# A change to a kernel

A Trainium2 kernel in Tile. Each change is traced through the code before it is run; then its result is given, and at the end why.

## The inputs

From the reference program:

~~~python
D_MODEL = 1024
BATCH = 1
SEQ = 1024
DEPTH = 1
N_MEM = 256
EPS = 1e-6
MIX_WIDTH = D_MODEL
ATTN_WIDTH = MIX_WIDTH // 2
ATTN_HEAD_DIM = 64
ATTN_Q_HEADS = ATTN_WIDTH // ATTN_HEAD_DIM
ATTN_KV_HEADS = ATTN_Q_HEADS // 4
ATTN_KV_WIDTH = ATTN_KV_HEADS * ATTN_HEAD_DIM
WINDOW = 128
BLOCK = 128
HGRN_WIDTH = MIX_WIDTH - ATTN_WIDTH
HGRN_VAL_DIM = 128
HGRN_HEADS = HGRN_WIDTH // HGRN_VAL_DIM
HGRN_KEY_DIM = 128
HGRN_FDIM = HGRN_HEADS * HGRN_KEY_DIM
CHUNK = 64
IN_SPLITS = (ATTN_WIDTH, ATTN_KV_WIDTH, ATTN_KV_WIDTH, HGRN_FDIM, HGRN_FDIM, HGRN_WIDTH, HGRN_WIDTH)
IN_PROJ_WIDTH = sum(IN_SPLITS)
CA_HEADS = 4
CA_HEAD_DIM = D_MODEL // CA_HEADS
CA_WIDTH = CA_HEADS * CA_HEAD_DIM
D_FF = 2816
CONV_WIDTH = 3
kernel_name = "hybrid_swa_sink_hgrn2_memxattn_convffn"
_first_inputs = setup_inputs
_narrow_inputs = setup_inputs
~~~

The reference program's inputs, by name, type and shape:

~~~text
x: float32 [1, 1024, 1024]
mem: float32 [1, 256, 1024]
mix_pre_norm: float32 [1, 1024]
w_in: float32 [1, 1024, 2816]
attn_sinks: float32 [1, 8]
hgrn_lb_logits: float32 [2, 512]
hgrn_out_norm: float32 [1, 128]
w_out: float32 [1, 1024, 1024]
mix_post_norm: float32 [1, 1024]
ca_pre_norm: float32 [1, 1024]
mem_norm: float32 [1, 1024]
ca_wq: float32 [1, 1024, 1024]
ca_wk: float32 [1, 1024, 1024]
ca_wv: float32 [1, 1024, 1024]
ca_wo: float32 [1, 1024, 1024]
ca_post_norm: float32 [1, 1024]
ffn_pre_norm: float32 [1, 1024]
ffn_w_up: float32 [1, 1024, 5632]
ffn_conv_w: float32 [1, 3, 5632]
ffn_conv_b: float32 [1, 5632]
ffn_w_down: float32 [1, 2816, 1024]
ffn_post_norm: float32 [1, 1024]
~~~

## The kernel

This version passes the check below.

~~~python
from contextlib import ExitStack
import numpy as np
import concourse.bass as bass
import concourse.tile as tile
from concourse import mybir
from concourse._compat import with_exitstack
F32 = mybir.dt.float32
F32R = mybir.dt.float32r
U8 = mybir.dt.uint8
AF = mybir.ActivationFunctionType
ALU = mybir.AluOpType
AX = mybir.AxisListType
PSUM = bass.MemoryType.PSUM
DRAM = bass.MemoryType.DRAM
P = 128
T = 1024
D = 1024
NM = 256
NB = T // P
KD = D // P
DFF = 2816
NF = DFF // P
EPS = 1e-6
NEG = -1e30
LEVELS = (1, 2, 4, 8, 16)
SWA_WAIT = 3
LEV_WAIT = 2
C_QA, C_KA, C_VA, C_QH, C_FH, C_IH, C_GH = 0, 512, 640, 768, 1280, 1792, 2304
@with_exitstack
def tile_layer(ctx: ExitStack, tc: tile.TileContext, a: dict, out: bass.AP):
    nc = tc.nc
    pe, act, dve, pool, sp = nc.tensor, nc.scalar, nc.vector, nc.gpsimd, nc.sync
    cpool = ctx.enter_context(tc.tile_pool(name="cpool", bufs=1))
    up = ctx.enter_context(tc.tile_pool(name="up", bufs=44))
    hs = ctx.enter_context(tc.tile_pool(name="hs", bufs=3))
    hh = ctx.enter_context(tc.tile_pool(name="hh", bufs=4))
    st = ctx.enter_context(tc.tile_pool(name="st", bufs=4))
    pj_pool = ctx.enter_context(tc.tile_pool(name="pj", bufs=2, space=PSUM))
    sm_pool = ctx.enter_context(tc.tile_pool(name="sm", bufs=4, space=PSUM))
    dram = ctx.enter_context(tc.tile_pool(name="dram", bufs=1, space=DRAM))
    count = [0]
    def nm(s):
        count[0] += 1
        return f"{s}_{count[0]}"
    def U(s, shape=(P, 1024), dt=F32):
        return up.tile(list(shape), dt, tag="u", name=nm(s))
    def HS(s, shape=(P, 1024), dt=F32):
        return hs.tile(list(shape), dt, tag="hs", name=nm(s))
    def HH(s, shape=(P, 1024), dt=F32):
        return hh.tile(list(shape), dt, tag="hh", name=nm(s))
    def ST(s, n):
        return st.tile([P, n], F32, tag=f"{s}{n}", name=nm(s))
    def PJ(s, shape=(P, 1024)):
        return pj_pool.tile(list(shape), F32, tag="pj", name=nm(s))
    def SM(s, shape=(P, 512)):
        return sm_pool.tile(list(shape), F32, tag="sm", name=nm(s))
    def split(src, hi, lo, eng=dve):
        act.copy(hi, src)
        eng.tensor_tensor(lo, src, hi.bitcast(F32), op=ALU.subtract)
    def split_u(src, s, shape=(P, 1024), eng=dve):
        hi, lo = U(s + "h", shape, F32R), U(s + "l", shape, F32R)
        split(src, hi, lo, eng)
        return hi, lo
    def rstd(ss, n=1, eps=EPS):
        r = ST("rstd", n)
        pool.tensor_scalar(r, ss, eps, None, op0=ALU.add)
        pool.tensor_tensor(r, r, mhalf[:, :n], op=ALU.pow)
        return r
    def mean_sq(src, junk):
        ss = ST("ss", 1)
        act.activation(junk, src, AF.Square, scale=1.0 / 32, accum_out=ss)
        return ss
    def bcast_row(v, s, alloc):
        t = alloc(s)
        sp.dma_start(t, v.rearrange("(a n) -> a n", a=1).to_broadcast([P, D]))
        return t
    late = tc.keep_in_program_order
    ident = cpool.tile([P, P], F32, name="ident")
    dve.memset(ident, 0.0)
    pool.affine_select(out=ident, in_=ident, compare_op=ALU.not_equal, fill=1.0,
                       base=0, pattern=[[-1, P]], channel_multiplier=1)
    mhalf = cpool.tile([P, 8], F32, name="mhalf")
    dve.memset(mhalf, -0.5)
    def load_x(tb, alloc):
        t = alloc("x")
        sp.dma_start(t, a["x"][tb * P:(tb + 1) * P, :])
        return t
    def tok_norm(xt, wrow, h):
        r = rstd(mean_sq(xt, h if h is not xt else U("sq")))
        dve.scalar_tensor_tensor(h, xt, r[:, 0:1], wrow, op0=ALU.mult, op1=ALU.mult)
        return h
    def new_half(s):
        return [(U(s + "h", (P, 2, 512), F32R), U(s + "l", (P, 2, 512), F32R)) for _ in range(4)]
    def turn_block(h, dst, b):
        c = slice(b * P, (b + 1) * P)
        for g in range(2):
            ps = SM("tp", (P, 4, P))
            for i in range(4):
                ft = g * 4 + i
                pe.transpose(ps[:, i, :], h[:, ft * P:(ft + 1) * P], ident)
            for i in range(2):
                act.copy(dst[2 * g + i][0][:, :, c], ps[:, 2 * i:2 * i + 2, :])
            for i in range(2):
                hi, lo = dst[2 * g + i]
                dve.tensor_tensor(lo[:, :, c], ps[:, 2 * i:2 * i + 2, :], hi[:, :, c].bitcast(F32), op=ALU.subtract)
    w_in, w_out, w_up, w_dn = a["w_in"], a["w_out"], a["ffn_w_up"], a["ffn_w_down"]
    def cols(w, *cs):
        return ("cols", [(w, c, n) for c, n in cs])
    def rows(w, *rs):
        return ("rows", [(w, r, n) for r, n in rs])
    order = [cols(w_in, (C_KA, P)), ("wide", [(w_in, C_VA, P), (w_in, C_IH, P)])]
    for j in range(4):
        order.append(cols(w_in, (C_QA + 64 * j, 64), (C_QA + 256 + 64 * j, 64)))
        if j == 1:
            order.append(("wide", [(w_in, C_IH + P, 2 * P)]))
        if j == 3:
            order.append(cols(w_in, (C_IH + 3 * P, P)))
        order += [cols(w_in, (c + P * j, P)) for c in (C_GH, C_QH, C_FH)]
    order += [cols(a["ca_wk"], (P * i, P)) for i in range(KD)]
    for k in range(KD):
        order.append(cols(a["ca_wv"], (P * k, P)))
        order.append(rows(w_out, (64 * k, 64), (256 + 64 * k, 64)) if k < 4 else rows(w_out, (P * k, P)))
    order += [cols(a["ca_wq"], (P * i, P)) for i in range(KD)]
    order += [rows(a["ca_wo"], (P * k, P)) for k in range(KD)]
    loaded, ready, taken, cap = [], [], [0], [len(order)]
    n_cq = len(order) - 2 * KD
    cap[0] = n_cq
    def load_next():
        kind, arg = order[len(loaded)]
        if kind == "rows":
            t, o = (HS if arg[0][0] is a["ca_wo"] else U)("w"), 0
            for w, r, n in arg:
                sp.dma_start(t[o:o + n], w[r:r + n, :])
                o += n
        elif kind == "cols":
            t, o = U("w", (P, KD, P)), 0
            for w, c, n in arg:
                sp.dma_start(t[:, :, o:o + n], w[:, c:c + n].rearrange("(k p) n -> p k n", p=P))
                o += n
        elif kind == "wide":
            t = [U("w", (P, 4, 256)) for _ in range(2)]
            for i in range(2):
                o = 0
                for w, c, n in arg:
                    sp.dma_start(t[i][:, :, o:o + n], w[512 * i:512 * i + 512, c:c + n]
                                 .rearrange("(k p) n -> p k n", p=P))
                    o += n
        loaded.append(t)
    def ahead(la, sa):
        while len(loaded) < min(taken[0] + la, cap[0]):
            load_next()
        while len(ready) < min(taken[0] + sa, cap[0]):
            n = len(ready)
            t, (kind, arg) = loaded[n], order[n]
            loaded[n] = None
            if kind == "wide":
                t = [split_u(t[i], "w", (P, 4, 256)) for i in range(2)]
            else:
                t = split_u(t, "w", (P, KD, P) if kind == "cols" else (P, 1024),
                            pool if n == 0 or arg[0][0] is a["ca_wo"] and n % 2 else dve)
            ready.append(t)
    def weight(la=3, sa=1):
        taken[0] += 1
        ahead(la, 0)
        ahead(0, sa)
        r = ready[taken[0] - 1]
        ready[taken[0] - 1] = None
        return r
    lanes = [[], []]
    def tick():
        for lane in lanes:
            if lane:
                try:
                    next(lane[0])
                except StopIteration:
                    lane.pop(0)
    def drain():
        while any(lanes):
            tick()
    def feat_part(ps, wp, hts, t0, n):
        whi, wlo = wp
        half, c = t0 // 512, t0 % 512
        m = 0
        for k in range(KD):
            hhi, hlo = hts[half][k // 2]
            for l, r in ((whi, hhi), (whi, hlo), (wlo, hhi)):
                pe.matmul(ps[:, t0:t0 + n], l[:, k, :], r[:, k % 2, c:c + n],
                          start=(m == 0), stop=(m == 23))
                m += 1
    def feat(ps, wp, hts):
        whi, wlo = wp
        for k in range(KD):
            for j, (l, sel) in enumerate(((whi, 0), (whi, 1), (wlo, 0))):
                for half in range(2):
                    pe.matmul(ps[:, half * 512:(half + 1) * 512], l[:, k, :],
                              hts[half][k // 2][sel][:, k % 2, :],
                              start=(k == 0 and j == 0), stop=(k == KD - 1 and j == 2))
            tick()
    def to_tokens(src, s):
        dst = U(s, (P, NB, P))
        ps = PJ("tt", (P, NB, P))
        for b in range(NB):
            pe.transpose(ps[:, b, :], src[:, b * P:(b + 1) * P], ident)
        act.copy(dst, ps)
        return dst
    def wide_block(ps, wp, hts, tb):
        half, c = tb // 4, (tb % 4) * P
        m = 0
        for k in range(KD):
            hhi, hlo = hts[half][k // 2]
            whi, wlo = wp[k // 4]
            for l, r in ((hhi, whi), (hhi, wlo), (hlo, whi)):
                pe.matmul(ps[:, tb % 4, :], l[:, k % 2, c:c + P], r[:, k % 4, :],
                          start=(m == 0), stop=(m == 23))
                m += 1
            if k % 4 == 3:
                tick()
    hT = [new_half("hT"), new_half("hT")]
    xs = [load_x(0, U)]
    wrow = bcast_row(a["mix_pre_norm"], "wmix", U)
    xs += [load_x(1, U)]
    load_next()
    xs += [load_x(tb, U) for tb in range(2, 4)]
    load_next()
    xs += [load_x(tb, U) for tb in range(4, 8)]
    ps_k = PJ("pk")
    va, vh0 = U("va", (P, NB, P)), U("vh", (P, NB, P))
    for tb in range(2):
        tok_norm(xs[tb], wrow, xs[tb])
    for q in range(4):
        if q == 0:
            first = [weight(2, 0)]
        for tb in (2 * q, 2 * q + 1):
            turn_block(xs[tb], hT[tb // 4], tb % 4)
        if q == 0:
            first.append(weight(3, 0))
        if q < 3:
            for tb in (2 * q + 2, 2 * q + 3):
                tok_norm(xs[tb], wrow, xs[tb])
        else:
            ahead(3, 1)
        feat_part(ps_k, first[0], hT, q * 256, 256)
        if q % 2 == 0:
            ps_v = PJ("pv", (P, 4, 256))
        for tb in (2 * q, 2 * q + 1):
            wide_block(ps_v, first[1], hT, tb)
        if q % 2 == 1:
            act.copy(va[:, 2 * q - 2:2 * q + 2, :], ps_v[:, :, :P])
            act.copy(vh0[:, 2 * q - 2:2 * q + 2, :], ps_v[:, :, P:])
    ka = U("ka")
    act.copy(ka, ps_k)
    pv1 = HH("pv1", (P, 2, P))
    par = cpool.tile([P, 192], F32, name="par")
    late(sp.dma_start(pv1[0:1, 0, :], a["hgrn_out_norm"].rearrange("(r n) -> r n", n=P)))
    late(sp.dma_start(pv1[1:9, 0, :], a["hgrn_lb_logits"].rearrange("l (r n) -> (l r) n", n=P)))
    late(sp.dma_start(pv1[9:53, 0, :], a["ffn_conv_b"].rearrange("(r n) -> r n", n=P)))
    late(sp.dma_start(pv1[53:97, 0, :], a["ffn_conv_w"][0].rearrange("(r n) -> r n", n=P)))
    late(sp.dma_start(pv1[0:44, 1, :], a["ffn_conv_w"][1].rearrange("(r n) -> r n", n=P)))
    late(sp.dma_start(pv1[44:88, 1, :], a["ffn_conv_w"][2].rearrange("(r n) -> r n", n=P)))
    pst = SM("pst")
    pe.transpose(pst[:, 0:97], pv1[:97, 0, :], ident[:97, :97])
    pe.transpose(pst[:, 97:185], pv1[:88, 1, :], ident[:88, :88])
    late(dve.tensor_copy(par[:, :185], pst[:, :185]))
    for i in range(3):
        c = 53 + 44 * i + NF
        dve.tensor_scalar(par[:, c + 1:c + NF], par[:, c + 1:c + NF], -1.0, None, op0=ALU.mult)
    onw = cpool.tile([P, 1], F32, name="onw")
    dve.tensor_scalar(onw, par[:, 0:1], float(P ** 0.5), None, op0=ALU.mult)
    def conv_b(j):
        return par[:, 9 + j:10 + j]
    def conv_w(i, j):
        c = 53 + 44 * i + j
        return par[:, c:c + 1]
    lbm = cpool.tile([P, 4], F32, name="lbm")
    lb = cpool.tile([P, 4], F32, name="lb")
    omlb = cpool.tile([P, 4], F32, name="omlb")
    ksc = cpool.tile([P, 4], F32, name="ksc")
    e0 = cpool.tile([P, 8], F32, name="e0")
    dve.tensor_tensor(lbm, par[:, 1:5], par[:, 5:9], op=ALU.max)
    dve.tensor_tensor(e0[:, 0:4], par[:, 1:5], lbm, op=ALU.subtract)
    dve.tensor_tensor(e0[:, 4:8], par[:, 5:9], lbm, op=ALU.subtract)
    act.activation(e0, e0, AF.Exp)
    dve.tensor_tensor(lbm, e0[:, 0:4], e0[:, 4:8], op=ALU.add)
    dve.reciprocal(lbm, lbm)
    dve.tensor_tensor(lb, e0[:, 0:4], lbm, op=ALU.mult)
    dve.tensor_tensor(omlb, e0[:, 4:8], lbm, op=ALU.mult)
    dve.tensor_scalar(ksc, omlb, float(P ** -0.5), None, op0=ALU.mult)
    sink = cpool.tile([P, 8], F32, name="sink")
    late(sp.dma_start(sink, a["attn_sinks"].rearrange("(a n) -> a n", a=1).to_broadcast([P, 8])))
    cst = HH("cst")
    swam = cst[:, :2 * P]
    late(sp.dma_start(swam, a["swa_mask"]))
    lvm = cpool.tile([P, 6, 32], U8, name="lvm")
    lvf = HS("lvf", (P, 6, 32))
    late(sp.dma_start(lvf, a["lev_mask"]))
    late(dve.tensor_copy(lvm, lvf))
    AT = U("AT", (P, NB, P))
    late(pool.memset(AT, 0.0))
    Ad = cst[:, 2 * P:4 * P].rearrange("p (n t) -> p n t", t=32)
    late(pool.memset(Ad, 0.0))
    HEADS = (slice(0, 64), slice(64, P))
    def head_split(src, s, lo):
        hi = [U(s + "s", (P, 1024), F32R) for _ in range(2)]
        for h, r in enumerate(HEADS):
            act.copy(hi[h][r], src[r])
            dve.tensor_tensor(lo[h][r], src[r], hi[h][r].bitcast(F32), op=ALU.subtract)
        return hi
    kal = [U("kal", (P, 1024), F32R) for _ in range(2)]
    kah = head_split(ka, "ka", kal)
    for t in (kah, kal):
        for h, r in enumerate(HEADS):
            sp.dma_start(t[h][HEADS[1 - h]].bitcast(F32), t[h][r].bitcast(F32))
    def q_split(src):
        lo = U("qal", (P, 1024), F32R)
        hi = head_split(src, "qa", [lo, lo])
        for h, r in enumerate(HEADS):
            sp.dma_start(hi[h][HEADS[1 - h]].bitcast(F32), lo[r].bitcast(F32))
        return hi
    mT = [None] * 8
    def swa(j, q):
        for g in range(2):
            s = [HS("s", (P, 2, 2, 2 * P)) for _ in range(2)]
            mx = ST("mx", 8)
            for i in range(2):
                pss = [SM("s", (P, 2, 2 * P)) for _ in range(2)]
                first = g == 0 and i == 0
                for b in range(2):
                    n = g * 4 + 2 * i + b
                    lo = P if n == 0 else 0
                    qc, kc = slice(n * P, (n + 1) * P), slice((n - 1) * P + lo, (n + 1) * P)
                    for h in range(2):
                        pe.matmul(pss[h][:, b, lo:], q[h][:, qc], kah[h][:, kc], start=True, stop=False)
                        pe.matmul(pss[h][:, b, lo:], q[h][:, qc], kal[h][:, kc], start=False, stop=True)
                if first:
                    pool.memset(s[i][:, 0, :, :P], NEG)
                for h in range(2):
                    if first:
                        parts = ((0, 1, P), (1, 2, 0))
                    else:
                        parts = ((0, 2, 0),)
                    for b0, b1, lo in parts:
                        dve.scalar_tensor_tensor(
                            s[i][:, b0:b1, h, lo:], pss[h][:, b0:b1, lo:], 0.125,
                            swam[:, lo:].rearrange("p (a k) -> p a k", a=1)
                            .to_broadcast([P, b1 - b0, 2 * P - lo]),
                            op0=ALU.mult, op1=ALU.add)
                yield
            for i in range(2):
                dve.tensor_reduce(mx[:, 4 * i:4 * i + 4], s[i], axis=AX.X, op=ALU.max)
            sk = sink[:, j:j + 5:4].rearrange("p (a k) -> p a k", a=1).to_broadcast([P, 4, 2])
            mx3 = mx.rearrange("p (a k) -> p a k", k=2)
            dve.tensor_tensor(mx3, mx3, sk, op=ALU.max)
            nmx = ST("nmx", 8)
            dve.tensor_scalar(nmx, mx, -1.0, None, op0=ALU.mult)
            es = ST("es", 8)
            dve.tensor_tensor(es.rearrange("p (a k) -> p a k", k=2), sk,
                              mx3, op=ALU.subtract)
            act.activation(es, es, AF.Exp)
            sm = ST("sum", 8)
            for b in range(4):
                for h in range(2):
                    c = 2 * b + h
                    t = s[b // 2][:, b % 2, h]
                    act.activation(t, t, AF.Exp, bias=nmx[:, c:c + 1], accum_out=sm[:, c:c + 1])
            dve.tensor_tensor(sm, sm, es, op=ALU.add)
            ri = ST("ri", 8)
            dve.reciprocal(ri, sm)
            for b in range(4):
                t = s[b // 2][:, b % 2]
                dve.tensor_tensor(t, t, ri[:, 2 * b:2 * b + 2].rearrange("p (a k) -> p a k", k=1)
                                   .to_broadcast([P, 2, 2 * P]), op=ALU.mult)
            for _ in range(SWA_WAIT):
                yield
            po = SM("po", (P, 4, P))
            for b in range(4):
                n = g * 4 + b
                kbs = (1,) if n == 0 else (0, 1)
                pt = SM("pt", (P, 2, 2, P))
                ptt = HS("ptt", (P, 2, 2, P))
                for h in range(2):
                    for kb in kbs:
                        pe.transpose(pt[:, h, kb, :], s[b // 2][:, b % 2, h, kb * P:(kb + 1) * P], ident)
                act.copy(ptt[:, :, kbs[0]:, :], pt[:, :, kbs[0]:, :])
                yield
                for h in range(2):
                    r = slice(64 * h, 64 * h + 64)
                    for kb in kbs:
                        pe.matmul(po[r, b, :], va[:, n - 1 + kb, r], ptt[:, h, kb, :],
                                  start=(kb == kbs[0]), stop=(kb == 1))
            act.copy(mT[j][:, g * 512:(g + 1) * 512], po)
    def hgrn(j, f, qP, kS, v):
        Tt = HH("Tt")
        def v3(t, h):
            return t.rearrange("p (n w h) -> p n w h", w=2, h=h)
        for li, h in enumerate((0,) + LEVELS):
            ps = SM("lv", (P, NB, 32))
            for c in range(NB):
                for b in range(4):
                    o = c * P + b * 32
                    pe.matmul(ps[b * 32:(b + 1) * 32, c, :], kS[:, o:o + 32], qP[:, o:o + 32],
                              start=True, stop=True, tile_position=(0, b * 32))
            dve.copy_predicated(Ad, lvm[:, li:li + 1, :].to_broadcast([P, NB, 32]), ps)
            if h == 0:
                dve.tensor_tensor(qP, qP, f, op=ALU.mult)
                tot, off = f, 0
            else:
                tot, off = merge(qP, kS, tot, Tt, off, h)
            for _ in range(LEV_WAIT):
                yield
        for b in range(4):
            pool.tensor_copy(AT[b * 32:(b + 1) * 32, :, b * 32:(b + 1) * 32],
                             Ad[b * 32:(b + 1) * 32])
        ps = SM("lv", (P, NB, 32))
        for c in range(NB):
            for b in (0, 2):
                o = c * P + b * 32
                pe.matmul(ps[b * 32:(b + 1) * 32, c, :], kS[:, o:o + 32], qP[:, o + 32:o + 64],
                          start=True, stop=True, tile_position=(0, b * 32))
        for b in (0, 2):
            act.copy(AT[b * 32:(b + 1) * 32, :, b * 32 + 32:b * 32 + 64], ps[b * 32:(b + 1) * 32])
        tot, off = merge(qP, kS, tot, Tt, off, 32)
        for _ in range(LEV_WAIT):
            yield
        ps = SM("lv", (P, NB, 64))
        for c in range(NB):
            o = c * P
            pe.matmul(ps[:64, c, :], kS[:, o:o + 64], qP[:, o + 64:o + P], start=True, stop=True)
        act.copy(AT[:64, :, 64:], ps[:64])
        tot, off = merge(qP, kS, tot, Tt, off, 64)
        for _ in range(LEV_WAIT):
            yield
        S = HH("S", (P, NB, P))
        kT = HH("kT", (P, NB, P))
        for g in range(2):
            ps = SM("kt", (P, 4, P))
            for b in range(4):
                c = g * 4 + b
                if c < NB - 1:
                    pe.transpose(ps[:, b, :], kS[:, c * P:(c + 1) * P], ident)
            e = 4 if g == 0 else 3
            act.copy(kT[:, g * 4:g * 4 + e, :], ps[:, :e])
            yield
        for g in range(2):
            ps = SM("ds", (P, 4, P))
            for b in range(4):
                c = g * 4 + b
                if c == NB - 1:
                    break
                pe.matmul(ps[:, b, :], kT[:, c, :], v[:, c, :], start=True, stop=True)
                if c == 0:
                    dve.tensor_copy(S[:, 1, :], ps[:, b, :])
                else:
                    dve.scalar_tensor_tensor(S[:, c + 1, :], S[:, c, :], Tt[:, off + c:off + c + 1],
                                             ps[:, b, :], op0=ALU.mult, op1=ALU.add)
            yield
        ons = []
        for g in range(2):
            po = SM("o", (P, 4, P))
            ss = ST("oss", 4)
            for b in range(4):
                c = g * 4 + b
                pe.matmul(po[:, b, :], AT[:, c, :], v[:, c, :], start=True, stop=(c == 0))
                if c > 0:
                    pe.matmul(po[:, b, :], qP[:, c * P:(c + 1) * P], S[:, c, :], start=False, stop=True)
            on = HH("on", (P, 4, P))
            for b in range(4):
                act.activation(on[:, b, :], po[:, b, :], AF.Square, accum_out=ss[:, b:b + 1])
            r = rstd(ss, 4, EPS * P)
            dve.tensor_tensor(on, po, r.rearrange("p (a k) -> p a k", k=1).to_broadcast([P, 4, P]),
                              op=ALU.mult)
            ons.append(on)
            yield
        for _ in range(2):
            yield
        for g in range(2):
            pt = SM("ot", (P, 4, P))
            for b in range(4):
                pe.transpose(pt[:, b, :], ons[g][:, b, :], ident)
            m = mT[4 + j][:, g * 512:(g + 1) * 512]
            dve.scalar_tensor_tensor(m, pt.rearrange("p a k -> p (a k)"), onw[:, 0:1], m,
                                     op0=ALU.mult, op1=ALU.mult)
            yield
    def merge(qP, kS, tot, Tt, off, h):
        n = T // h
        src = tot[:, off:off + n] if tot is Tt else tot
        t2 = src.rearrange("p (n w) -> p n w", w=2)
        q4 = qP.rearrange("p (n w h) -> p n w h", w=2, h=h)
        k4 = kS.rearrange("p (n w h) -> p n w h", w=2, h=h)
        bc = [P, n // 2, h]
        dve.tensor_tensor(k4[:, :, 0, :], k4[:, :, 0, :], t2[:, :, 1:2].to_broadcast(bc), op=ALU.mult)
        dve.tensor_tensor(q4[:, :, 1, :], q4[:, :, 1, :], t2[:, :, 0:1].to_broadcast(bc), op=ALU.mult)
        noff = off + n if tot is Tt else 0
        dve.tensor_tensor(Tt[:, noff:noff + n // 2], t2[:, :, 0], t2[:, :, 1], op=ALU.mult)
        return Tt, noff
    ms = []
    def mem_load():
        for i in range(2):
            t = HS("mem")
            sp.dma_start(t, a["mem"][i * P:(i + 1) * P, :])
            ms.append(t)
        wrow = bcast_row(a["mem_norm"], "wmem", HS)
        for t in ms:
            tok_norm(t, wrow, t)
    mem = []
    def mem_norm():
        mem_load()
        for _ in range(6):
            yield
        for q in range(2):
            hi, lo = U("memh", (P, 4, NM), F32R), U("meml", (P, 4, NM), F32R)
            for i in range(2):
                ps = SM("tm", (P, 2, NM))
                for i2 in range(2):
                    ft = q * 4 + i * 2 + i2
                    for b in range(2):
                        pe.transpose(ps[:, i2, b * P:(b + 1) * P], ms[b][:, ft * P:(ft + 1) * P], ident)
                split(ps, hi[:, 2 * i:2 * i + 2, :], lo[:, 2 * i:2 * i + 2, :])
                yield
            mem.append((hi, lo))
    vh = [vh0, None, None, None]
    for j in range(4):
        w = weight()
        ps = PJ("pqa")
        feat(ps, w, hT)
        mT[j] = U("mTa")
        act.copy(mT[j], ps)
        lanes[0].append(swa(j, q_split(mT[j])))
        if j == 3:
            lanes[0].append(mem_norm())
        if j == 1:
            w = weight()
            vh[1:3] = [U("vh", (P, NB, P)) for _ in range(2)]
            for half in range(2):
                ps = PJ("pv", (P, 4, 256))
                for b in range(4):
                    wide_block(ps, w, hT, half * 4 + b)
                for i in range(2):
                    act.copy(vh[1 + i][:, half * 4:half * 4 + 4, :], ps[:, :, i * P:(i + 1) * P])
        if j == 3:
            w = weight()
            ps = PJ("pi")
            feat(ps, w, hT)
            vtmp = U("vtmp")
            act.copy(vtmp, ps)
            vh[3] = to_tokens(vtmp, "vh")
        v, vh[j] = vh[j], None
        w = weight()
        ps = PJ("pg")
        feat(ps, w, hT)
        mT[4 + j] = U("mTh")
        act.activation(mT[4 + j], ps, AF.Silu)
        w = weight()
        ps = PJ("pq")
        feat(ps, w, hT)
        qP = U("qP")
        act.activation(qP, ps, AF.Silu)
        w = weight()
        ps = PJ("pf")
        feat(ps, w, hT)
        f = U("f")
        kS = U("kS")
        act.activation(f, ps, AF.Sigmoid)
        act.activation(kS, ps, AF.Sigmoid, scale=-1.0)
        dve.tensor_scalar(f, f, omlb[:, j:j + 1], lb[:, j:j + 1], op0=ALU.mult, op1=ALU.add)
        dve.tensor_scalar(kS, kS, ksc[:, j:j + 1], None, op0=ALU.mult)
        lanes[1].append(hgrn(j, f, qP, kS, v))
    cvd = dram.tile([4, P, 2, NM], F32, name="cvd")
    def mem_proj(s):
        res = [U(s, (P, 4, NM)) for _ in range(2)] if s == "ckT" else None
        for dp in range(4):
            ps = PJ("pm", (P, 2, NM))
            for i in range(2):
                whi, wlo = weight(4, 2)
                if s == "cvT":
                    wo.append(weight(4, 2))
                n = 0
                for k in range(KD):
                    mh, ml = mem[k // 4]
                    for l, r in ((whi, mh), (whi, ml), (wlo, mh)):
                        pe.matmul(ps[:, i, :], l[:, k, :], r[:, k % 4, :],
                                  start=(n == 0), stop=(n == 23))
                        n += 1
                    if k % 4 == 3:
                        tick()
            if res is None:
                t = HH("cv", (P, 2, NM))
                act.copy(t, ps)
                sp.dma_start(cvd[dp], t)
            else:
                act.copy(res[dp // 2][:, (dp % 2) * 2:(dp % 2) * 2 + 2, :], ps)
        return res
    wo = []
    while lanes[0]:
        tick()
    ckT = mem_proj("ckT")
    mem_proj("cvT")
    drain()
    def tok_mm(ps, lhs, rhs):
        for k in range(KD):
            lhi, llo = lhs[k]
            rhi, rlo = rhs[k]
            for j, (l, r) in enumerate(((lhi, rhi), (lhi, rlo), (llo, rhi))):
                for ch in range(2):
                    pe.matmul(ps[:, ch * 512:(ch + 1) * 512], l, r[:, ch * 512:(ch + 1) * 512],
                              start=(k == 0 and j == 0), stop=(k == KD - 1 and j == 2))
    def post(src, wrow, xt, alloc):
        y = alloc("y")
        r = rstd(mean_sq(src, y))
        dve.tensor_tensor(y, src, wrow, op=ALU.mult)
        dve.scalar_tensor_tensor(y, y, r[:, 0:1], xt, op0=ALU.mult, op1=ALU.add)
        return y
    w_post = bcast_row(a["mix_post_norm"], "wpost", HS)
    w_pre = bcast_row(a["ca_pre_norm"], "wpre", HH)
    x1d = dram.tile([NB, P, D], F32, name="x1d")
    hT = []
    def out_split(tb):
        mh, ml = U("mh", (P, KD, P), F32R), U("ml", (P, KD, P), F32R)
        for k in range(KD):
            split(mT[k][:, tb * P:(tb + 1) * P], mh[:, k, :], ml[:, k, :])
        return [(mh[:, k, :], ml[:, k, :]) for k in range(KD)]
    def out_mm(m):
        ps = PJ("po")
        tok_mm(ps, m, wo)
        return ps
    def out_post(tb, ps):
        xt = load_x(tb, HH)
        x1 = post(ps, w_post, xt, HS)
        sp.dma_start(x1d[tb], x1)
        tok_norm(x1, w_pre, xt)
        if tb % 4 == 0:
            hT.append(new_half("hT2"))
        turn_block(xt, hT[tb // 4], tb % 4)
    pend, ms = None, [out_split(0), out_split(1)]
    for tb in range(NB):
        ps = out_mm(ms.pop(0))
        if tb + 2 < NB:
            ms.append(out_split(tb + 2))
        if pend is not None:
            out_post(*pend)
        if tb == NB - 2:
            cap[0] = len(order)
            ahead(3, 1)
        pend = (tb, ps)
    VW = []
    def cv_split(h):
        t = HH("cv", (P, 2, NM))
        sp.dma_start(t, cvd[h])
        return split_u(t, "cv", (P, 2, NM))
    def vw_prep(h):
        return cv_split(h), [weight(3, 2) for _ in range(2)]
    PT = [[] for _ in range(4)]
    qT = [None] * KD
    def query(i):
        w, ps = weight(), PJ("cq")
        feat(ps, w, hT)
        qT[i] = split_u(ps, "cq")
    w2 = [weight(3, 2), weight(3, 1)]
    ps2 = [PJ("cq"), PJ("cq")]
    for half in range(2):
        for i in range(2):
            feat_part(ps2[i], w2[i], hT, half * 512, 512)
        if half == 0:
            out_post(*pend)
    for i in range(2):
        qT[i] = split_u(ps2[i], "cq")
    def scores(h):
        kh, kl = split_u(ckT[h // 2][:, (h % 2) * 2:(h % 2) * 2 + 2, :], "ck", (P, 2, NM))
        p = [HH("p", (P, 4, NM)) for _ in range(2)]
        for t2 in range(4):
            ps = SM("sc", (P, 2, NM))
            for i in range(2):
                c = slice((2 * t2 + i) * P, (2 * t2 + i + 1) * P)
                m = 0
                for d in range(2):
                    qh, ql = qT[2 * h + d]
                    for l, r in ((qh, kh), (qh, kl), (ql, kh)):
                        pe.matmul(ps[:, i, :], l[:, c], r[:, d, :], start=(m == 0), stop=(m == 5))
                        m += 1
                yield
            mx = ST("cmx", 2)
            dve.tensor_reduce(mx, ps, axis=AX.X, op=ALU.max)
            dve.tensor_scalar(mx, mx, -1.0 / 16, None, op0=ALU.mult)
            sm = ST("csum", 2)
            pt = p[t2 // 2][:, (t2 % 2) * 2:(t2 % 2) * 2 + 2, :]
            for i in range(2):
                act.activation(pt[:, i, :], ps[:, i, :], AF.Exp, scale=1.0 / 16, bias=mx[:, i:i + 1],
                               accum_out=sm[:, i:i + 1])
            ri = ST("cri", 2)
            dve.reciprocal(ri, sm)
            dve.tensor_tensor(pt, pt, ri.rearrange("p (a k) -> p a k", k=1).to_broadcast([P, 2, NM]),
                              op=ALU.mult)
        for _ in range(3):
            yield
        for half in range(2):
            hi, lo = U("pth", (P, 2, 512), F32R), U("ptl", (P, 2, 512), F32R)
            for mt in range(2):
                ps = SM("tp")
                for b in range(4):
                    pe.transpose(ps[:, b * P:(b + 1) * P], p[half][:, b, mt * P:(mt + 1) * P], ident)
                split(ps, hi[:, mt, :], lo[:, mt, :])
                yield
            PT[h].append((hi, lo))
    for h in range(3):
        lanes[0].append(scores(h))
        query(2 * h + 2)
        if h == 2:
            cv0 = cv_split(0)
            ahead(4, 3)
        query(2 * h + 3)
    lanes[0].append(scores(3))
    cur = cv0, [weight(3, 2) for _ in range(2)]
    for h in range(4):
        (vh, vl), wr = cur
        for mt in range(2):
            ps = PJ("vw")
            for d in range(2):
                for j, (l, r) in enumerate(((vh, wr[d][0]), (vh, wr[d][1]), (vl, wr[d][0]))):
                    for ch in range(2):
                        pe.matmul(ps[:, ch * 512:(ch + 1) * 512], l[:, d, mt * P:(mt + 1) * P],
                                  r[:, ch * 512:(ch + 1) * 512],
                                  start=(d == 0 and j == 0), stop=(d == 1 and j == 2))
                tick()
            VW.append(split_u(ps, "VW"))
            if mt == 0 and h < 3:
                cur = vw_prep(h + 1)
    drain()
    w_post = bcast_row(a["ca_post_norm"], "wpost", HS)
    w_pre = bcast_row(a["ffn_pre_norm"], "wpre", HH)
    x2d = dram.tile([NB, P, D], F32, name="x2d")
    gd = dram.tile([8, NF // 2, P, 512], F32, name="gd")
    wsd = dram.tile([8, NF // 2, P, 512], F32, name="wsd")
    hR = []
    def att_mm(tb):
        ps = PJ("co")
        c = slice((tb % 4) * P, (tb % 4 + 1) * P)
        tok_mm(ps, [(PT[h][tb // 4][0][:, mt, c], PT[h][tb // 4][1][:, mt, c])
                    for h in range(4) for mt in range(2)], VW)
        return ps
    def att_norm(tb, ps, filler=()):
        xt = HH("x1")
        sp.dma_start(xt, x1d[tb])
        x2 = post(ps, w_post, xt, HS)
        sp.dma_start(x2d[tb], x2)
        for f in filler:
            f()
        tok_norm(x2, w_pre, xt)
        return xt
    def att_turn(tb, h):
        if tb % 4 == 0:
            hR.append([U("hR", (P, 2, 512)) for _ in range(4)])
        c = slice((tb % 4) * P, (tb % 4 + 1) * P)
        for g in range(2):
            pt = SM("tp", (P, 4, P))
            for i in range(4):
                ft = g * 4 + i
                pe.transpose(pt[:, i, :], h[:, ft * P:(ft + 1) * P], ident)
            for i in range(2):
                act.copy(hR[tb // 4][2 * g + i][:, :, c], pt[:, 2 * i:2 * i + 2, :])
    raws, pw = {}, {}
    def up_src(j, half):
        c = P * j + (DFF if half else 0)
        return w_up[:, c:c + P].rearrange("(k p) n -> p k n", p=P)
    def up_load(j):
        if j < NF:
            raws[j] = [U("w", (P, KD, P)) for _ in range(2)]
            for half in range(2):
                sp.dma_start(raws[j][half], up_src(j, half))
    def wprep(j, n):
        if j >= NF:
            return
        ga, va_ = raws[j][:2]
        a1, a2, v1, v2 = ga[:, :4], ga[:, 4:], va_[:, :4], va_[:, 4:]
        if n == 5:
            raws[j].append(U("s", (P, 2, 4, P)))
            dve.tensor_tensor(raws[j][2][:, 0], v1, v2, op=ALU.add)
        elif n == 6:
            dve.tensor_tensor(raws[j][2][:, 1], raws[j][2][:, 0], a1, op=ALU.add)
        elif n == 3:
            dve.tensor_tensor(a2, a2, raws[j][2][:, 1], op=ALU.add)
        elif n == 7:
            dve.tensor_tensor(v1, v1, a1, op=ALU.add)
        wsplit(j, n, a1 if n == 1 else a2 if n in (2, 3) else v2 if n == 4 else v1 if n == 7
               else raws[j][2][:, n - 5])
    def wsplit(j, n, src):
        t = U("w", (P, 2, 4, P), F32R)
        split(src, t[:, 0], t[:, 1])
        pw[j, n] = t[:, 0], t[:, 1]
    tq = {}
    full, early_c, late_c = slice(0, 512), slice(0, 384), slice(384, 512)
    def rsplit(n, src, c=full):
        if n not in tq:
            tq[n] = [[U("th", (P, 2, 512), F32R) for _ in range(2)],
                     [U("tl", (P, 2, 512), F32R) for _ in range(2)]]
        for i in range(2):
            split(src[i][:, :, c], tq[n][0][i][:, :, c], tq[n][1][i][:, :, c])
    def t1(c):
        for x, y in zip(hR[0][:2], hR[1][:2]):
            dve.tensor_tensor(x[:, :, c], x[:, :, c], y[:, :, c], op=ALU.subtract)
        rsplit(5, hR[0][:2], c)
    def t3():
        for y, z in zip(hR[1][:2], hR[1][2:]):
            dve.tensor_tensor(y, z, y, op=ALU.subtract)
        rsplit(7, hR[1][:2])
    def t2():
        for x, z in zip(hR[0][:2], hR[1][2:]):
            dve.scalar_tensor_tensor(x, x, -1.0, z, op0=ALU.mult, op1=ALU.subtract)
        rsplit(6, hR[0][:2])
    def t4():
        for x, z in zip(hR[0][:2], hR[0][2:]):
            dve.scalar_tensor_tensor(x, x, -1.0, z, op0=ALU.mult, op1=ALU.subtract)
        rsplit(4, hR[0][:2])
    def run(ps, lhs, rhs, start, stop):
        (wh, wl), (th, tl) = lhs, rhs
        m, last = 0, 3 * len(wh) - 1
        for k in range(len(wh)):
            for l, r in ((wh, th), (wh, tl), (wl, th)):
                pe.matmul(ps, l[k], r[k // 2][:, k % 2, :], start=start and m == 0,
                          stop=stop and m == last, skip_group_check=True)
                m += 1
    def prod(ps, j, n, start, stop):
        run(ps, [[t[:, k, :] for k in range(4)] for t in pw.pop((j, n))], tq[n], start, stop)
    def plain(ps, w, half):
        p = (1, 2) if half == 0 else (0, 3)
        run(ps, [[t[:, k, :] for k in range(KD)] for t in w],
            [tq[p[0]][i] + tq[p[1]][i] for i in range(2)], True, True)
    def conv(u, j, c):
        act.activation(c, u, AF.Identity, scale=conv_w(2, j), bias=conv_b(j))
        dve.scalar_tensor_tensor(c[:, 1:], u[:, :T - 1], conv_w(1, j), c[:, 1:],
                                 op0=ALU.mult, op1=ALU.add)
        dve.scalar_tensor_tensor(c[:, 2:], u[:, :T - 2], conv_w(0, j), c[:, 2:],
                                 op0=ALU.mult, op1=ALU.add)
    def gate(u, j):
        g = HS("c")
        conv(u, j, g)
        act.activation(g, g, AF.Gelu_apprx_tanh)
        return g
    def value(u, j, g):
        c = HH("c")
        conv(u, NF + j, c)
        dve.tensor_tensor(c, g, c, op=ALU.mult)
        rows_out(j, c)
    held = {}
    def rows_out(j, c):
        m = j // 2
        if j % 2 == 0:
            t = U("gt", (P, 2, 512))
            dve.tensor_tensor(t[:, 0], c[:, :512], c[:, 512:], op=ALU.subtract)
            sp.dma_start(gd[1, m], c[:, :512])
            sp.dma_start(gd[5, m], t[:, 0])
            held[m] = c, t
        else:
            c0, t = held.pop(m)
            t4 = U("gt", (P, 512))
            dve.scalar_tensor_tensor(t[:, 1], t[:, 0], -1.0, c[:, 512:], op0=ALU.mult, op1=ALU.subtract)
            dve.tensor_tensor(c0[:, 512:], c[:, 512:], c0[:, 512:], op=ALU.subtract)
            dve.scalar_tensor_tensor(t4, t[:, 1], -1.0, c[:, :512], op0=ALU.mult, op1=ALU.subtract)
            sp.dma_start(gd[2, m], c[:, :512])
            sp.dma_start(gd[3, m], c[:, 512:])
            sp.dma_start(gd[6, m], t[:, 1])
            sp.dma_start(gd[7, m], c0[:, 512:])
            sp.dma_start(gd[4, m], t4)
    def dn_src(k, half, m):
        r = (2 * m + k) * P
        return w_dn[r:r + P, half * 512:half * 512 + 512]
    def dn_sums(m):
        t = U("ws", (P, 2, 512))
        pool.dma_start(t[:, 0], dn_src(0, 1, m))
        pool.dma_start(t[:, 1], dn_src(0, 0, m))
        pool.dma_start(t[:, 0], dn_src(1, 1, m), accum_op=ALU.add)
        pool.dma_start(t[:, 1], dn_src(0, 1, m), accum_op=ALU.add)
        pool.dma_start(wsd[5, m], t[:, 0])
        pool.dma_start(wsd[7, m], t[:, 1])
        pool.dma_start(t[:, 0], dn_src(0, 0, m), accum_op=ALU.add)
        pool.dma_start(wsd[6, m], t[:, 0])
        pool.dma_start(t[:, 0], dn_src(1, 0, m), accum_op=ALU.add)
        pool.dma_start(wsd[3, m], t[:, 0])
    class Pair:
        def __init__(self, j, x=None, z=None):
            self.j = j
            if x is None:
                xz = PJ("xz", (P, 2, 512))
                x, z = xz[:, 0], xz[:, 1]
            self.x, self.z = x, z
            self.ug = HS("ug")
        def q1(self):
            prod(self.x, self.j, 1, True, True)
            act.copy(self.ug[:, :512], self.x)
        def q2(self):
            y = SM("y")
            prod(y, self.j, 2, True, True)
            dve.tensor_tensor(self.ug[:, :512], y, self.ug[:, :512], op=ALU.add)
        def q5(self):
            self.uv = HH("uv")
            prod(self.z, self.j, 5, True, True)
            act.copy(self.uv[:, 512:], self.z)
        def q6(self):
            prod(self.x, self.j, 6, False, True)
            act.copy(self.ug[:, 512:], self.x)
        def q3(self):
            prod(self.z, self.j, 3, False, True)
            dve.tensor_tensor(self.ug[:, 512:], self.z, self.ug[:, 512:], op=ALU.add)
        def q7(self):
            prod(self.x, self.j, 7, False, True)
            dve.tensor_tensor(self.uv[:, 512:], self.x, self.uv[:, 512:], op=ALU.add)
        def q4(self):
            prod(self.x, self.j, 4, False, True)
            act.copy(self.uv[:, :512], self.x)
    NM2 = NF // 2
    PASSES = (1, 5, 6, 3, 7, 2, 4)
    steps = [(n, m) for n in PASSES for m in range(NM2)]
    dn_raw, dn_op = [], []
    def dn_load():
        n, m = steps[len(dn_raw)]
        t = U("dn", (P, 2, 512))
        sp.dma_start(t[:, 1], {1: dn_src(0, 0, m), 2: dn_src(1, 0, m), 4: dn_src(1, 1, m)}.get(n, wsd[n, m]))
        sp.dma_start(t[:, 0], gd[n, m])
        dn_raw.append(t)
    def dn_ahead(i, la, sa):
        while len(dn_raw) < min(i + la, len(steps)):
            dn_load()
        while len(dn_op) < min(i + sa, len(steps)):
            k = len(dn_op)
            dn_op.append(split_u(dn_raw[k], "dn", (P, 2, 512)))
            dn_raw[k] = None
    pend = None
    for tb in range(NB):
        ps = att_mm(tb)
        if pend is not None:
            att_turn(pend[0], att_norm(*pend))
        if tb < 2:
            t = U("w", (P, KD, P))
            sp.dma_start(t, up_src(0, tb))
            raws[0, tb] = t
        elif tb < 4:
            pw[0, tb - 2] = split_u(raws.pop((0, tb - 2)), "w", (P, KD, P))
        if tb == 5:
            rsplit(1, hR[0][:2])
        if tb == 6:
            rsplit(2, hR[0][2:])
        pend = (tb, ps)
    up_load(1)
    up_load(2)
    ug, uv = PJ("ug"), PJ("uv")
    plain(ug[:, :512], pw[0, 0], 0)
    plain(uv[:, :512], pw[0, 1], 0)
    c0 = early_c
    h = att_norm(*pend, filler=[lambda: rsplit(0, hR[1][:2], c0), lambda: rsplit(3, hR[1][2:], c0)])
    wprep(1, 1)
    wprep(1, 2)
    cur = Pair(1, SM("x"), SM("z"))
    cur.q1()
    att_turn(NB - 1, h)
    t1(c0)
    rsplit(0, hR[1][:2], late_c)
    rsplit(3, hR[1][2:], late_c)
    cur.q2()
    plain(ug[:, 512:], pw[0, 0], 1)
    g = gate(ug, 0)
    t1(late_c)
    wprep(1, 5)
    plain(uv[:, 512:], pw[0, 1], 1)
    t2()
    wprep(1, 6)
    tq[0] = pw[0, 0] = pw[0, 1] = None
    cur.q5()
    value(uv, 0, g)
    cur.q6()
    wprep(1, 3)
    t3()
    wprep(1, 7)
    cur.q3()
    wprep(2, 1)
    wprep(1, 4)
    t4()
    cur.q7()
    wprep(2, 5)
    g = gate(cur.ug, 1)
    wprep(2, 2)
    wprep(2, 6)
    up_load(3)
    for j in range(2, NF):
        prev, cur = cur, Pair(j)
        if j % 2 == 0:
            dn_sums(j // 2 - 1)
            if j == NF - 2:
                dn_sums(j // 2)
        cur.q1()
        wprep(j, 3)
        wprep(j, 7)
        cur.q5()
        wprep(j + 1, 1)
        wprep(j, 4)
        up_load(j + 2)
        if j == NF - 1:
            dn_ahead(0, 3, 1)
        cur.q2()
        wprep(j + 1, 5)
        wprep(j + 1, 2)
        if j == NF - 1:
            dn_ahead(0, 6, 3)
        cur.q6()
        wprep(j + 1, 6)
        prev.q4()
        value(prev.uv, j - 1, g)
        if j < NF - 1:
            cur.q3()
            cur.q7()
            g = gate(cur.ug, j)
    def dn_mm(ps, i, b, start, stop):
        hi, lo = dn_op[i]
        c = slice(b * P, b * P + P)
        for k, (l, r) in enumerate(((hi, hi), (hi, lo), (lo, hi))):
            pe.matmul(ps, l[:, 0, c], r[:, 1, :], start=start and k == 0, stop=stop and k == 2,
                      skip_group_check=True)
    bank_a, bank_b = [], []
    yacc = [None] * NB
    n1, n2 = slice(0, 512), slice(512, 1024)
    fins = {}
    def fin_half(tb, src, ch):
        if tb not in fins:
            fins[tb] = HH("x2"), HS("yw"), ST("ss", 2)
            sp.dma_start(fins[tb][0], x2d[tb])
        xt, yw, ss = fins[tb]
        c = (n1, n2)[ch]
        act.activation(junk[:, c], src, AF.Square, scale=1.0 / 32, accum_out=ss[:, ch:ch + 1])
        dve.tensor_tensor(yw[:, c], src, w_fpost[:, c], op=ALU.mult)
    def finish(tb):
        xt, yw, ss = fins.pop(tb)
        r = ST("rstd", 1)
        pool.tensor_scalar(r, ss[:, 0:1], ss[:, 1:2], EPS, op0=ALU.add, op1=ALU.add)
        pool.tensor_tensor(r, r, mhalf[:, :1], op=ALU.pow)
        for c in (n1, n2):
            dve.scalar_tensor_tensor(yw[:, c], yw[:, c], r[:, 0:1], xt[:, c], op0=ALU.mult, op1=ALU.add)
            sp.dma_start(out[tb * P:(tb + 1) * P, c], yw[:, c])
    def drain_pass(n, b, ps):
        tb = b if n in (1, 2, 4) else b + 4
        if n == 1 or n == 5:
            yacc[tb] = yacc[tb] or U("yacc")
            act.copy(yacc[tb][:, n1 if n == 1 else n2], ps)
        elif n == 6:
            act.copy(yacc[tb][:, n1], ps)
        elif n != 4:
            y = yacc[tb][:, n2 if n == 7 else n1]
            dve.tensor_tensor(y, ps, y, op=ALU.add)
        if n == 4:
            fin_half(tb, ps, 1)
            finish(tb)
    later = []
    def down():
        for p, n in enumerate(PASSES[:-1]):
            if n == 1:
                bank_a.extend(SM("dn") for _ in range(4))
            elif n == 5:
                for _ in range(2):
                    t = PJ("dn", (P, 2, 512))
                    bank_b.extend((t[:, 0], t[:, 1]))
            elif n == 2:
                for i in range(2):
                    t = PJ("dn", (P, 2, 512))
                    bank_b[2 * i:2 * i + 2] = [t[:, 0], t[:, 1]]
            bank = (bank_a, bank_b)[p % 2]
            for m in range(NM2):
                i = p * NM2 + m
                more = max(0, min(11, (i - 3 * NM2) // 2))
                dn_ahead(i, *((7, 4) if p == 0 else (5 + more, 2 + more)))
                for b in range(4):
                    dn_mm(bank[b], i, b, n in (1, 5, 2) and m == 0, m == NM2 - 1)
                dn_op[i] = None
                if later and m % 2 == 1:
                    later.pop(0)()
                yield
            for b in range(4):
                drain_pass(n, b, bank[b])
            if n == 7:
                for tb in range(4, NB):
                    later.append(lambda tb=tb: (fin_half(tb, yacc[tb][:, n1], 0),
                                                fin_half(tb, yacc[tb][:, n2], 1), finish(tb)))
        base = 6 * NM2
        for b in range(4):
            fin_half(b, yacc[b][:, n1], 0)
            for m in range(NM2):
                dn_ahead(base + m, NM2, NM2)
                dn_mm(bank_a[b], base + m, b, False, m == NM2 - 1)
                if b == 3:
                    dn_op[base + m] = None
            drain_pass(4, b, bank_a[b])
            yield
    steps_of = down()
    def go(n):
        for _ in range(n):
            next(steps_of, None)
    cur.q3()
    go(1)
    cur.q7()
    g = gate(cur.ug, NF - 1)
    go(2)
    cur.q4()
    go(1)
    value(cur.uv, NF - 1, g)
    w_fpost = bcast_row(a["ffn_post_norm"], "wfp", U)
    dve.tensor_scalar(w_fpost[:, n2], w_fpost[:, n2], -1.0, None, op0=ALU.mult)
    junk = U("junk")
    for _ in steps_of:
        pass
_INS = ['x', 'mem', 'mix_pre_norm', 'w_in', 'attn_sinks', 'hgrn_lb_logits', 'hgrn_out_norm',
        'w_out', 'mix_post_norm', 'ca_pre_norm', 'mem_norm', 'ca_wq', 'ca_wk', 'ca_wv', 'ca_wo',
        'ca_post_norm', 'ffn_pre_norm', 'ffn_w_up', 'ffn_conv_w', 'ffn_conv_b', 'ffn_w_down',
        'ffn_post_norm']
def _constants():
    q = np.arange(P)[:, None]
    k = np.arange(2 * P)[None, :]
    d = q + P - k
    swa = np.where((d >= 0) & (d < P), 0.0, NEG).astype(np.float32)
    s = (np.arange(P) % 32)[:, None, None]
    t = np.arange(32)[None, None, :]
    lev = [s == t] + [(s // h + 1 == t // h) & (t // h % 2 == 1) for h in LEVELS]
    lev = np.concatenate(lev, axis=1).astype(np.float32)
    return {"swa_mask": swa, "lev_mask": np.ascontiguousarray(lev)}
def kernel(**inputs):
    import concourse.bacc as _bacc
    from concourse.bass_utils import run_bass_kernel_spmd as _run
    nc = _bacc.Bacc("TRN2", target_bir_lowering=False, num_devices=1)
    arrays, args = {}, {}
    data = {}
    for name in _INS:
        v = np.asarray(inputs[name])
        data[name] = v if name == 'hgrn_lb_logits' else v[0]
    data.update(_constants())
    for name, v in data.items():
        v = np.ascontiguousarray(v)
        arrays[f"in_{name}"] = v
        args[name] = nc.dram_tensor(f"in_{name}", v.shape, mybir.dt.from_np(v.dtype),
                                    kind="ExternalInput").ap()
    out = nc.dram_tensor("out_0", (T, D), F32, kind="ExternalOutput").ap()
    with tile.TileContext(nc) as tc:
        tile_layer(tc, args, out)
    r = _run(nc, [arrays], core_ids=[0])
    return r.results[0]["out_0"].reshape(1, T, D)
~~~

## The check

Each version is built for the chip and then run in the instruction-level simulator with its race detector on. The run must end, and the outputs must be finite and agree with the reference within bounds. A version can fail by a data race, a semaphore race, a deadlock, NaN or inf, wrong values, a read of memory that it has not written, or a refusal by the build. The simulator fills memory that was never written with NaN and refuses most reads of bytes that still belong to an earlier tile. Tile gives a tile its slot at its first write; tiles of one tag take their slots in the order in which the code first writes them, while other ready work may be reordered; a deadlock over slots is found when the kernel is built.

## Change 1, to the kernel above

~~~diff
--- before.py
+++ after.py
@@ -31,7 +31,7 @@
     nc = tc.nc
     pe, act, dve, pool, sp = nc.tensor, nc.scalar, nc.vector, nc.gpsimd, nc.sync
     cpool = ctx.enter_context(tc.tile_pool(name="cpool", bufs=1))
-    up = ctx.enter_context(tc.tile_pool(name="up", bufs=44))
+    up = ctx.enter_context(tc.tile_pool(name="up", bufs=34))
     hs = ctx.enter_context(tc.tile_pool(name="hs", bufs=3))
     hh = ctx.enter_context(tc.tile_pool(name="hh", bufs=4))
     st = ctx.enter_context(tc.tile_pool(name="st", bufs=4))
~~~

### Trace

1. The diff has one hunk. `up` goes from `bufs=44` to `bufs=34`. Every `U(...)` tile has tag `"u"`, so all share these slots. No shape, index, PSUM bank, semaphore or other pool changes.

2. Space. The largest "u" tile is [P, 1024] in 4 bytes, 4 KiB per partition. The pool shrinks from 176 to 136 KiB, so a space refusal cannot arise. No operand changes engine or dtype.

3. What remains is slot supply. A new tile waits at its first write until a slot is free, and first writes of the tag come in code order. Instructions that need no unwritten "u" tile may run early and release slots. The question: is there a first write at which 34 tiles are live, each held by a reader that needs that write or a later one?

4. Attention phase. PT holds 4 heads x 2 halves x 2 = 16 tiles and VW 8 x 2 = 16. With `raws[0,0]` that is 33, and `hR.append([U("hR", ...) for _ in range(4)])` asks for four more. Does this close a cycle? `att_mm(1)` to `att_mm(3)` and their norms need no "u" tile: they use PSUM, HS and HH, and `hh` has four buffers. After `att_mm(3)` the eight first-half PT tiles are free. Code-order liveness exceeds 34 here, yet reordering can rescue it, so this alone is not a proof.

5. FFN residents. `rsplit` gives each `tq[n]` four tiles of (P, 2, 512). `tq[0]` is dropped after `plain`. `tq[1]` to `tq[7]` are read by `prod` through j = 21, so 7 x 4 = 28 slots stay occupied in the loop. Six are left for everything else.

6. Filling `tq`. At `t3`, `tq` 1, 2, 3, 5, 6 hold 20. The subtract releases `hR[1][2:]`, and each pair in `hR[1][:2]` is released after its split. With early products and early in-place adds, this stage and `t4` can still fit. The chain survives at best to the loop.

7. The `gt` tile. `rows_out(0)`, from `value(uv, 0, g)`, first writes `t = U("gt", (P, 2, 512))` and stores it in `held[0]`. Its last uses are in `rows_out(1)`: the DMA of `t[:, 1]` and the operation writing `t4 = U("gt", (P, 512))` from `t[:, 1]`. So `t` cannot be released before `t4` has a slot. `rows_out(1)` is reached by `value(prev.uv, j - 1, g)` at j = 2, after `wprep(j + 1, 6)`.

8. Iteration j = 2, first writes in order: `ws` of `dn_sums(0)`, pw(2,3), pw(2,7), pw(3,1), pw(2,4), two of `up_load(4)`, then `wprep(3, 5)` with its sum tile `s` and pw(3,5), then pw(3,2), pw(3,6), then `t4`. Take the most favourable schedule: `ws` stored and released, every written product consumed (`q1` of pair 3 included), `raws[2]` fully released.

9. Live at pw(3,5):
 - `tq[1..7]`: 28, read by later products.
 - `gt` of row 0: 1, held until `t4`, a later first write.
 - `raws[3]` weights: 2. `ga` holds `a2`, read by `wprep(3, 2)`, whose tile comes later; `va_` holds `v2` and `v1`, read by `wprep(3, 4)` and `wprep(3, 7)`.
 - `raws[4]` weights: 2, just loaded by `up_load(j + 2)` and read only in later `wprep(4, ...)`.
 - the sum tile of j = 3: 1, read by the split into pw(3,5) itself.
 The total is 34.

10. pw(3,5) is then the 35th tile. Can any of the 34 go early? `tq` needs products of j = 3 onward, such as pw(3,5) itself. `gt` needs `t4`, queued behind pw(3,5). `raws[3]` needs pw(3,2); `raws[4]` needs tiles of j = 4; the sum tile needs pw(3,5). None can. With 44 slots the same point has ten to spare, which agrees with the constant of the passing code.

11. The forecast rests on step 10: the favourable schedule still closes a slot cycle, so it holds on every schedule, and a less generous scheduler stops sooner, for instance at step 4. No value or race fault ranks ahead, because the build meets the cycle before anything runs. A deadlock over "u" slots is expected.

Verdict before the run: it deadlocks (chance of passing: 3 in 100).

### Result

The version deadlocked.

~~~text
DeadlockException: Deadlock detected!
Tile wl_260_2126 (needed by I-2128, InstTensorTensor from kernel.py::59) is waiting for a slot of tag 'u' of pool 'up' (bufs=34); all of that tag's slots are held by AT_90_688, hTh_11_95, hTh_13_97, hTh_15_99, hTh_1_85, hTh_3_87, hTh_5_89, hTh_7_91, hTh_9_93, hTl_10_94, hTl_12_96, hTl_14_98, hTl_16_100, hTl_2_86, hTl_4_88, hTl_6_90, hTl_8_92, kS_257_2118, kal_91_691, kal_92_692, kas_93_693, kas_94_694, mTa_171_1346, mTa_99_758, mTh_125_905, mTh_246_2003, qP_251_2060, va_30_128, vh_178_1363, vh_179_1364, w_247_2005, w_252_2062, w_258_2123, wh_259_2125.
If the tiles on a line above must be live at the same time, raise bufs= for their tag or give some of them another tag.
  line 1135, in kernel: with tile.TileContext(nc) as tc:
~~~

## Why change 1 failed

Another version passed the same check. Against the failing version:

~~~diff
--- before.py
+++ after.py
@@ -31,7 +31,7 @@
     nc = tc.nc
     pe, act, dve, pool, sp = nc.tensor, nc.scalar, nc.vector, nc.gpsimd, nc.sync
     cpool = ctx.enter_context(tc.tile_pool(name="cpool", bufs=1))
-    up = ctx.enter_context(tc.tile_pool(name="up", bufs=34))
+    up = ctx.enter_context(tc.tile_pool(name="up", bufs=44))
     hs = ctx.enter_context(tc.tile_pool(name="hs", bufs=3))
     hh = ctx.enter_context(tc.tile_pool(name="hh", bufs=4))
     st = ctx.enter_context(tc.tile_pool(name="st", bufs=4))
@@ -961,11 +961,11 @@
     plain(uv[:, 512:], pw[0, 1], 1)
     t2()
     wprep(1, 6)
+    wprep(1, 3)
     tq[0] = pw[0, 0] = pw[0, 1] = None
     cur.q5()
     value(uv, 0, g)
     cur.q6()
-    wprep(1, 3)
     t3()
     wprep(1, 7)
     cur.q3()
@@ -1095,7 +1095,8 @@
     g = gate(cur.ug, NF - 1)
     go(2)
     cur.q4()
-    go(1)
+    dn_ahead(3, 9, 8)
+    go(2)
     value(cur.uv, NF - 1, g)
     w_fpost = bcast_row(a["ffn_post_norm"], "wfp", U)
     dve.tensor_scalar(w_fpost[:, n2], w_fpost[:, n2], -1.0, None, op0=ALU.mult)
~~~

The cut to `bufs=34` leaves too few "u" slots in the mixer loop. The message shows `split_u` of a loaded weight: `wh_259` has its slot, and the subtract into `wl_260` needs another. By the naming order this is the first `weight()` of `j == 2`, where `ahead(0, sa)` splits the weight after the one in use.

The holders total 34. `hTh`/`hTl` take 16, and `AT`, `va`, two `kal` and two `kas` take 6; all are read by later heads. Four `mT` tiles wait for `out_split`. `vh_178` and `vh_179`, with `qP_251` and `kS_257`, feed `hgrn`. Three raw `w` tiles and `wh_259` complete the count.

`w_247` is likely the source of the blocked subtract. `w_252` and `w_258` wait for later splits, whose "u" tiles come after `wl_260`. `qP_251` and `kS_257` likely stay because `hgrn(1)` shares the "sm" slots with `swa(2)`, whose `q_split` tiles also come after `wl_260`.

The deciding rule, slots given at first write in code order, comes from the check's text; the message gives the full holder list. Restoring `bufs=44` cures the shortage, and those ten extra slots protected the same lines in the passing kernel.

On a chip. The build stops while the instructions are being ordered, so no program exists and nothing reaches a chip.

The trace in hindsight. The outcome and the cut line were right, but the cycle named in steps 7 to 10 is not the one met. Step 6's limit, "The chain survives at best to the loop", is not contradicted, but it is far too late: the build stops in the mixer, on `wl_260`. Step 3 asked the right question, but no step counted the mixer loop, where 16 `hT` tiles, `AT`, `va`, four key tiles, four `mT` tiles, two `vh` tiles, `qP`, `kS` and four weight tiles fill 34 slots.

Recounted, step 9 gives 28 + 1 + 2 + 2 + 1 = 34, and `pw(3,5)` would be the 35th. That later cycle is not run; the result neither confirms nor refutes it. The passing version does not have it, with 44 slots. Step 4's doubt is also unsettled.

To carry over. When `bufs` of a tag shared by a whole kernel is cut, count at each phase in code order the tiles still awaiting later readers, starting with the earliest loop, and test whether their release needs a tile queued behind the blocked one.
